# A change to a kernel

A Trainium2 kernel in raw Bass. Each change is traced through the code before it is run; then its result is given, and at the end why.

## The inputs

From the reference program:

~~~python
D_MODEL = 1024
BATCH = 1
SEQ = 256
DEPTH = 2
CHUNK = 64
HEAD_DIM = 64
H_A = 8
LEFT_CHUNKS = 8
REL_MAX = 256
H_B = 4
H_C = 8
H_IDX = 4
D_IDX = 64
TOPK_MAX = 256
H_X = 4
MEM_LEN = 256
D_FF = -(-8 * D_MODEL // (3 * 256)) * 256
QB = 128
ROPE_THETA = 10000.0
EPS = 1e-6
W_A = H_A * HEAD_DIM
W_B = H_B * 2 * HEAD_DIM
W_C = H_C * HEAD_DIM
IN_SPLITS = (W_A, W_A, W_A, W_B, W_B, W_B, W_C, W_C, W_C, H_IDX * D_IDX, D_IDX, H_IDX, 3 * D_MODEL)
N_IN = 3 * W_A + 3 * W_B + 3 * W_C + H_IDX * D_IDX + D_IDX + H_IDX + 3 * D_MODEL
REL_TABLE = CHUNK + REL_MAX
GRID_W = 64
CTX_LEN = 256
N_MOD = 9
RMS_EPS = 1e-6
GN_EPS = 1e-6
D_FF_2 = 2816
NA_HEADS = 8
NA_HEAD_DIM = 64
NA_WIDTH = NA_HEADS * NA_HEAD_DIM
WIN_R = 8
WIN_C = 16
HY_WIDTH = D_MODEL - NA_WIDTH
HY_BANDS = 8
HY_EMB = 1 + 2 * HY_BANDS
HY_ORDER = 64
HY_TARGET = 1e-2
HY_FAST_PCT = 0.3
HY_SLOW_PCT = 1.5
EVEN_IN = 3 * NA_WIDTH + 3 * HY_WIDTH
EVEN_CAT = NA_WIDTH + HY_WIDTH
RET_HEADS = 4
RET_CHUNK = 128
def setup_inputs(seed=0):
    out = dict(first_inputs(seed))
    for name, value in second_inputs(seed + 1).items():
        if name != "x":
            out[name + "_2"] = value
    return out
def setup_inputs(seed=0):
    import zlib
    import numpy as np
    out = dict(_drawn_inputs(seed))
    spreads = {}
    factors = {'norm_cross': 5.578,
     'mem_norm': 3.863,
     'na_q_gain_2': 8.0,
     'na_k_gain_2': 8.0,
     'na_rpb_2': 37.042,
     'hy_conv_b_2': 8.0,
     'hy_fb1_2': 7.221,
     'hy_fb2_2': 8.0,
     'hy_fb3_2': 5.084,
     'hy_freq_2': 8.0}
    for name, (base, spread) in spreads.items():
        noise = np.random.default_rng([zlib.crc32(name.encode()), seed]).standard_normal(out[name].shape)
        drawn = base * np.exp(spread * noise) if base else spread * noise
        out[name] = jnp.asarray(drawn.astype(out[name].dtype))
    for name, factor in factors.items():
        out[name] = (out[name] * factor).astype(out[name].dtype)
    return out
~~~

## The kernel

This version passes the check below. Parts that the changes do not touch are left out, as marked.

~~~python
import math
from contextlib import ExitStack
import numpy as np
import concourse.bass as bass
from concourse import mybir
F32 = mybir.dt.float32
F32R = mybir.dt.float32r
ALU = mybir.AluOpType
ACT = mybir.ActivationFunctionType
AX_X = mybir.AxisListType.X
P = 128
# ... lines 12 to 20 stand in the diff
    at, n = {}, 0
    for name, width in (
# ... lines 23 to 30 left out
COLS, NCOLS = column_layout()
# ... lines 32 to 48 left out
    pick = np.arange(128) % 32
# ... lines 50 to 52 left out
    pick = np.arange(128) % 64
    parts = []
# ... lines 55 to 65 left out
    wl = (f32(2.0 * math.pi) * np.arange(NT, dtype=f32)[:, None] / f32(NT)).astype(f32)
# ... lines 67 to 80 left out
class Engines:
    def __init__(self, names, sems):
        self.sems = sems
        self.queue = {n: [] for n in names}
        self.count = {n: 0 for n in sems}
        self.seen = {n: {} for n in names}
    def wait(self, eng, *after):
        stack = list(after)
        while stack:
# ... lines 90 to 96 left out
            if self.seen[eng].get(s, 0) < v:
                self.seen[eng][s] = v
                self.queue[eng].append(lambda e, s=s, v=v: e.wait_ge(self.sems[s], v))
    def op(self, eng, fn, *after):
        self.wait(eng, *after)
        self.count[eng] += 1
        self.queue[eng].append(lambda e: fn(e).then_inc(self.sems[eng], 1))
        return (eng, self.count[eng])
# ... lines 105 to 107 left out
    def dma(self, eng, sem, out, in_, *after):
        self.wait(eng, *after)
        self.count[sem] += 16
        self.queue[eng].append(lambda e: e.dma_start(out, in_).then_inc(self.sems[sem], 16))
        return (sem, self.count[sem])
# ... lines 113 to 116 left out
    def last(self):
        return [(n, self.count[n]) for n in ("pe", "dve", "act", "pool") if self.count[n]]
def build(nc, io, dbg=None):
    with ExitStack() as es:
# ... lines 121 to 137 stand in the diff
        E = Engines(names, sems)
        program(io, mem, banks, E, [], order, dbg)
        block = es.enter_context(nc.Block())
        for name, deco in (("sp", block.sync), ("act", block.scalar), ("pe", block.tensor), ("dve", block.vector), ("pool", block.gpsimd)):
            def run(e, name=name):
                for f in E.queue[name]:
                    f(e)
            deco(run)
def program(io, mem, banks, E, order, plan, dbg):
    X, A, AR = mem["X"], mem["A"], mem["AR"]
    base, ones, cols, small, epsc = (mem[n] for n in ("base", "ones", "cols", "small", "epsc"))
    next_dma = [0]
    def load(out, in_, *after, eng="act"):
        s = f"d{next_dma[0]}"
        next_dma[0] += 1
        return E.dma(eng, s, out, in_, *after)
    bank_free = [[] for _ in range(8)]
    bank_turn = {}
    def bank(group):
        k = bank_turn.get(group, 0)
        bank_turn[group] = k + 1
        return group[k % len(group)]
# ... lines 160 to 166 stand in the diff
    def op(eng, fn, *after):
        return E.op(eng, fn, *after)
# ... lines 169 to 175 left out
    def stt(out, in0, scalar, in1, op0, op1, *after):
        return op("dve", lambda e: e.scalar_tensor_tensor(out=out, in0=in0, scalar=scalar, in1=in1, op0=op0, op1=op1), *after)
    def tt(out, in0, in1, o, *after, eng="dve"):
        return op(eng, lambda e: e.tensor_tensor(out, in0, in1, o), *after)
    def ts(out, in0, s1, s2, op0, op1, *after):
        if s2 is None:
            return op("dve", lambda e: e.tensor_scalar(out, in0, s1, None, op0), *after)
        return op("dve", lambda e: e.tensor_scalar(out, in0, s1, s2, op0, op1), *after)
    def act(out, in_, fn, *after, **kw):
        return op("act", lambda e: e.activation(out, in_, fn, **kw), *after)
    def memset(out, v, *after, eng="pool"):
        return op(eng, lambda e: e.memset(out, v), *after)
    def mm(out, lhsT, rhs, start, stop, *after, mark=False):
        fn = lambda e: e.matmul(out, lhsT, rhs, start=start, stop=stop)
        if mark:
            return op("pe", fn, *after)
        E.quiet("pe", fn, *after)
    def turn(out, in_, *after):
        return op("pe", lambda e: e.transpose(out, in_, ident if in_.shape[0] == P else base[0:in_.shape[0], 0:in_.shape[0]]), *after)
    def split(v, hi, lo, *after):
        t = act(hi, v, ACT.Copy, *after)
        return [t, tt(lo, v, hi.bitcast(F32), ALU.subtract, t)]
# ... lines 198 to 201 left out
    class Pair:
# ... lines 203 to 205 left out
        def hi(self, c, a=0, b=None):
            return AR[:, self.h + c * self.T + a:self.h + c * self.T + (self.T if b is None else b)]
        def lo(self, c, a=0, b=None):
            return AR[:, self.l + c * self.T + a:self.l + c * self.T + (self.T if b is None else b)]
# ... lines 210 to 268 stand in the diff
        return mm(out, a[1], b[0], False, stop, mark=mark)
    pending = []
    def catch_up():
        todo = pending[:]
# ... lines 273 to 293 stand in the diff
                    if m == n // P - 1:
                        used(w, t)
                    yield
    def project_n(src, n0, ncols, x, toks, evacuate, group=PROJ):
        for b0 in range(0, ncols, 512):
            n = min(512, ncols - b0)
# ... lines 300 to 312 stand in the diff
                    if k0 + nk == x.n:
                        evacuate(b0 // 512, m, bs[m], t)
# ... lines 315 to 317 left out
    def run(*gens):
        for g in gens:
            for _ in g:
                pass
        catch_up()
    def chain(*gens):
        for g in gens:
            yield from g
    def pipeline(units, filler=None, per=0.0, side=None, last=True, every=1):
        live, units, owed, n = [], list(units), 0.0, 0
        while units or live:
            live = [u for u in live if next(u, StopIteration) is not StopIteration]
            if units:
                u = units.pop(0)
                next(u)
                live.append(u)
            n += 1
            if side is not None and n % every == 0:
                next(side, None)
            owed += per
            while filler is not None and owed >= 1:
                next(filler, None)
                owed -= 1
        if filler is not None and last:
            run(filler)
        catch_up()
    x3 = X[:, :].rearrange("p (c t) -> p c t", c=8)
# ... lines 345 to 355 left out
        E.wait(n, t_base, t_cols, t_ones, t_eps, t_x)
# ... lines 357 to 367 stand in the diff
        s3 = sc.rearrange("p (c s) -> p c s", s=2)
        free = []
        late = []
        for i in range(2):
# ... lines 372 to 385 stand in the diff
                        yield
# ... lines 387 to 393 stand in the diff
                        t = turn(banks[tb][:, 2 * m:2 * m + 2], r[:, m * P:(m + 1) * P], t, bank_free[tb] if m == 0 else None)
                    free[:] = [t]
# ... lines 396 to 404 left out
        yield
    filler = modulations()
# ... lines 407 to 419 stand in the diff
        k = 3 * j + 2
# ... lines 421 to 425 left out
    class Norm:
# ... lines 427 to 445 left out
        def finish(self, scale=1.0 / 1024):
# ... lines 447 to 451 left out
            self.t_rs = op("dve", lambda e: e.reciprocal(self.rs, self.rs), t)
# ... lines 453 to 466 stand in the diff
                        toks.append(act(u, u, ACT.Identity, t, scale=gs4[:, j, c, s:s + 1], bias=modt[i][:, 3 * j * 8 + c, s:s + 1]))
# ... lines 468 to 476 stand in the diff
            self.free = [[] for _ in range(n)]
            self.k = 0
        def get(self):
            i = self.k % self.n
            self.k += 1
            return i, A[:, self.off + i * self.size:self.off + (i + 1) * self.size], self.free[i]
# ... lines 483 to 493 left out
        i, pt, free = ptb.get()
# ... lines 495 to 500 left out
        toks = split(o, hi, lo, t)
# ... lines 502 to 504 left out
    def attention_unit(q, k, nk, vs, p0, hi, lo, pb, ptb, add=None, after=(), log=None, where=APART):
# ... lines 506 to 513 left out
        nm, rs, rr = (st[:, i:i + 1] for i in range(3))
# ... lines 515 to 525 left out
        pb.free[i] = [tr]
# ... lines 527 to 531 left out
        for kk in range(n):
            t = mm(o, vs[kk], pt[:, kk * P:(kk + 1) * P], kk == 0, kk == n - 1, t, bank_free[ob] if kk == 0 else None, mark=kk == n - 1)
        ptb.free[pi] = [t]
# ... lines 535 to 545 stand in the diff
    rope = A[:, ROPE:ROPE + 512]
    H1 = lambda: Pair(0, 2048, 8, NT)
    def first_block():
        t_rope = load(rope, io["k_rope"])
        mt = a3(17544, 8, NT)
        t_mem = load(mt, io["memT"])
# ... lines 552 to 557 stand in the diff
        for n in ("pool", "dve", "act"):
# ... lines 559 to 577 left out
    def add_x(scale, norm, dst=xl, T=NT):
        def f(m, b, t):
            t = stt(dst[:, m, :], banks[b][:, 0:T], scale, dst[:, m, :], ALU.mult, ALU.add, t)
            release(b, t)
            if norm is not None:
                norm.feed(m, dst[:, m, :], t)
        return f
    def next_norm(norm, x, pair, each=1, **kw):
        fill(2)
# ... lines 587 to 593 stand in the diff
        pb, ptb = Buffers(PB, 5, 256), Buffers(PT, 3, 256)
# ... lines 595 to 599 left out
        ox = Pair(hi, lo, 2, NT)
        for hd in range(4):
            r, p0 = hd // 2, hd % 2 * 64
            for t in range(2):
                s_ = slice(r * NT + t * P, r * NT + (t + 1) * P)
                units.append(attention_unit(
                    A[p0:p0 + 64, qx + s_.start:qx + s_.stop], xc[p0:p0 + 64, l * 4 + r, :], 256,
# ... lines 607 to 617 stand in the diff
        run(swiglu_in(io["w_gu"][l], h, hid, 0, 22, 15360, 8))
# ... lines 619 to 625 stand in the diff
        else:
            fill(2)
# ... lines 628 to 634 stand in the diff
        T = x.T
        bufs = Buffers(tmp, n_tmp, T)
        late = []
        for b0 in range(f0 * P, f1 * P, 512):
# ... lines 639 to 660 left out
            yield from project_t(w, half + b0, n, x, up, group=WIDE)
            late.pop()()
# ... lines 663 to 669 stand in the diff
            t_bias = memset(late_keys[0:64, :, o:o + 64], NEG, t_bias)
        rawb, tmpb = Buffers(RAWQ, 2, NT), Buffers(TMPQ, 1, NT)
        def plain(off, scale=1.0):
            def f(m, b, t):
                dst, src = A[:, off + m * NT:off + (m + 1) * NT], banks[b][:, 0:NT]
                release(b, act(dst, src, ACT.Copy, t, scale=scale) if m % 2 else ts(dst, src, scale, None, ALU.mult, None, t))
# ... lines 676 to 692 left out
        def values(off):
            def f(nb, m, b, t):
                release(b, copy(A[:, off + m * 512:off + (m + 1) * 512], banks[b][:, :], t))
            return f
        def indexer():
# ... lines 698 to 705 stand in the diff
                        first, last = kc == 0, kc == 7
                        fr = bank_free[bs[m]] if first else None
                        if m < 3:
                            if m < 2:
# ... lines 710 to 716 stand in the diff
                                s_ = (tk * P, (tk + 1) * P)
# ... lines 718 to 733 left out
        def twice(slot, ws, wt):
            out, toks = [], []
            for k, v in enumerate(ws):
                d = mem["split"][slot % SPLIT][:, 2048 * k + 1296:2048 * k + 1808].rearrange("p (c n) -> p c n", c=4)
                for s in range(2):
                    toks.append(copy(d[:, :, 64 * s:64 * s + 64], v[:, :, 256:320].bitcast(F32), wt, eng=("act", "dve")[k]))
                out.append(d)
            return out, toks
        def mm_mark():
            fn = E.queue["pe"].pop()
            E.count["pe"] += 1
            E.queue["pe"].append(lambda e: fn(e).then_inc(E.sems["pe"], 1))
            return ("pe", E.count["pe"])
        proj = {}
# ... lines 748 to 755 stand in the diff
        catch_up()
# ... lines 757 to 775 stand in the diff
                mask = A[:, MASK + (0 if t_ == 0 else 128):MASK + (128 if t_ == 0 else 384)]
# ... lines 777 to 821 left out
        def diff_unit(hd, t_):
# ... lines 823 to 835 left out
            i0, p0, f0 = pb.get()
            i1, p1, f1 = pb.get()
            p0, p1 = p0[:, 0:nk], p1[:, 0:nk]
            ta = act(p0, s2[:, 0, :], ACT.Exp, t, f0, bias=nm[:, 0:1], accum_out=rs[:, 0:1])
            tb = act(p1, s2[:, 1, :], ACT.Exp, f1, bias=nm[:, 1:2], accum_out=rs[:, 1:2])
            release(b, tb)
# ... lines 842 to 848 stand in the diff
            pi, pt, tr, t = transposed(p0, nk, ptb, t, BESIDE[1])
            pb.free[i0] = [tr]
            yield
            ob = bank(BESIDE[2])
            for m in range(t_ + 1):
                t = mm(banks[ob][:, 0:P], A[:, v + m * 512 + hd * P:v + m * 512 + (hd + 1) * P], pt[:, m * P:(m + 1) * P],
                       m == 0, m == t_, t, bank_free[ob] if m == 0 else None, mark=m == t_)
            ptb.free[pi] = [t]
# ... lines 857 to 871 stand in the diff
        t_sq = act(sq, ob, ACT.Square)
# ... lines 873 to 875 left out
        for br in "ac":
# ... lines 877 to 890 left out
        Y, TG = 7168, 9216
        py = Pair(11264, 13312, 8, NT)
        y = lambda m: A[:, Y + m * NT:Y + (m + 1) * NT]
        gb = Buffers(TG, 8, NT)
        ty = {}
        subln_done = False
        for nb in range(2):
            for br, name in enumerate("acb"):
# ... lines 899 to 920 left out
                if not subln_done:
                    subln()
# ... lines 923 to 933 stand in the diff
            for s in range(T // NT):
                v = x3[:, m, s * NT:(s + 1) * NT]
                sc = modt[i][:, k * 8 + m, s:s + 1] if half is None else half[:, m:m + 1]
                r = stt(v, banks[b][:, s * NT:(s + 1) * NT], sc, v, ALU.mult, ALU.add, t)
            release(b, r)
            if norm is not None:
                norm.feed(m, x3[:, m, 0:T], r)
        return f
    def ffn(i, k, w_in, w_out, h, norm):
        T = h.T
# ... lines 944 to 950 stand in the diff
        NM, SQB, RSB = 24576, 25088, 26112
# ... lines 952 to 980 left out
        E.wait("dve", ts(qg, cl("q_gain"), 0.125, None, ALU.mult, None))
        run(project_t(w, 0, 512, h, normed(QA, qg)))
        run(project_t(w, 512, 512, h, normed(KA, cl("k_gain"))))
        def values(nb, m, b, t):
            release(b, copy(A[:, VA + m * 512:VA + (m + 1) * 512], banks[b][:, :], t))
        run(project_n(w, 1024, 512, h, 4, values))
        def conv(off, k):
            def f(m, b, t):
                ch = 4 * k + m
                d = A[:, off + m * 512:off + (m + 1) * 512]
                d3 = d.rearrange("p (s t) -> p s t", s=2)
                u3 = banks[b][:, :].rearrange("p (s t) -> p s t", s=2)
                t = act(d, banks[b][:, :], ACT.Identity, t, scale=cl("conv_w", 12 + ch), bias=cl("conv_b", ch))
                t = stt(d3[:, :, 1:NT], u3[:, :, 0:NT - 1], cl("conv_w", ch), d3[:, :, 1:NT], ALU.mult, ALU.add, t)
                t = stt(d3[:, :, 0:NT - 1], u3[:, :, 1:NT], cl("conv_w", 24 + ch), d3[:, :, 0:NT - 1], ALU.mult, ALU.add, t)
                release(b, t)
# ... lines 997 to 1004 left out
        for hd in range(8):
            r, p0 = hd // 2, hd % 2 * 64
            for t_ in range(4):
                lat = t_ < 2
                k0 = 0 if lat else 256
                nk = 512 if lat else 256
                s_ = slice(r * 512 + t_ * P, r * 512 + (t_ + 1) * P)
                units.append(attention_unit(
                    A[p0:p0 + 64, QA + s_.start:QA + s_.stop], A[p0:p0 + 64, KA + r * 512 + k0:KA + r * 512 + 512], nk,
                    [A[:, VA + m * 512 + hd * 64:VA + m * 512 + hd * 64 + 64] for m in range(0 if lat else 2, 4)], p0,
# ... lines 1015 to 1021 stand in the diff
        ZT = VV
        t_dft = load(A[:, DFT:DFT + 2048], io["k_dft"], E.last())
        t_win = load(A[:, WIN:WIN + 1024], io["k_win"], E.last())
        t_fw = [load(A[0:17, FW:FW + 256], io["k_emb"], E.last()),
                load(A[0:17, FW + 256:FW + 320], io["hy_fw1_2"][0], E.last()),
# ... lines 1027 to 1033 stand in the diff
                t = turn(banks[b][:, m * P:(m + 1) * P], A[:, X1 + m * 512 + s_ * P:X1 + m * 512 + (s_ + 1) * P], bank_free[b] if m == 0 else None)
            release(b, copy(A[:, ZT + s_ * 512:ZT + (s_ + 1) * 512], banks[b][:, :], t))
# ... lines 1036 to 1038 left out
        for n in range(3):
# ... lines 1040 to 1052 left out
            for cst in TWO_PI_PARTS:
                t = stt(arg, kq, -cst, arg, ALU.mult, ALU.add, t)
            t = ts(arg, arg, 3.1415925, -3.1415925, ALU.min, ALU.max, t)
# ... lines 1056 to 1062 stand in the diff
            bf, bb = bank(PROJ), bank(PROJ)
# ... lines 1064 to 1078 left out
        HC = lambda k, m: A[:, HS + (k * 2 + m) * 512:HS + (k * 2 + m + 1) * 512]
# ... lines 1080 to 1090 left out
        E.fence()
# ... lines 1092 to 1098 stand in the diff
            tys = []
            for f in range(2):
                src = lambda m, s_=s_: A[:, ZT + (2 * s_ + m) * 512:ZT + (2 * s_ + m + 1) * 512]
                tc_ = forward(src, 0, f, zz(0, f))
# ... lines 1103 to 1110 left out
            for m in range(4):
# ... lines 1112 to 1123 left out
                toks = split(cv, cat2.hi(m, s_ * NT, (s_ + 1) * NT), cat2.lo(m, s_ * NT, (s_ + 1) * NT), t)
# ... lines 1125 to 1127 left out
        both = Pair(0, 0, 8, 512)
# ... lines 1129 to 1135 stand in the diff
        AX = SG
        t_ax = load(A[:, AX:AX + 1024], io["k_axial"], E.last())
# ... lines 1138 to 1163 left out
        def values(nb, m, b, t):
            release(b, copy(A[:, VR + m * 2048 + nb * 512:VR + m * 2048 + (nb + 1) * 512], banks[b][:, :], t))
# ... lines 1166 to 1172 stand in the diff
            t2 = stt(A[:, SG + m * NT:SG + (m + 1) * NT], th, 1.0, banks[b][:, 0:NT], ALU.add, ALU.mult, t1, turned)
            release(b, t2)
            gb.free[j] = [t2]
        run(project_t(w, 4096, 2048, h, gates, a=0, b_=NT))
        lg = mem["lgs"][:, 0:8]
        v = [mem["lgs"][:, 8 * k + 8:8 * k + 16] for k in range(6)]
        lo = cl("logit", 0, 8)
# ... lines 1180 to 1194 left out
        DC = lambda k: A[:, k * 512:(k + 1) * 512]
        t_dc = load(A[:, 0:3072], io["k_decay"], E.last())
# ... lines 1197 to 1203 stand in the diff
        e2_free = []
        def decay(hd):
            M = A[:, MT + (hd % 2) * 1024:MT + (hd % 2) * 1024 + 1024]
# ... lines 1207 to 1218 left out
        def retention_head(hd):
# ... lines 1220 to 1248 left out
            for qt in range(2):
# ... lines 1250 to 1265 stand in the diff
            for qt in range(2):
                jy, y, ty_ = ys[qt]
# ... lines 1268 to 1270 left out
                YB.free[jy] = [t]
# ... lines 1272 to 1277 stand in the diff
        for k in range(4):
            toks = split(A[:, SG + k * 1024:SG + (k + 1) * 1024], AR[:, VR + k * 1024:VR + (k + 1) * 1024],
                         AR[:, VR + 4096 + k * 1024:VR + 4096 + (k + 1) * 1024])
            for c in range(4):
                out.toks[4 * k + c] = toks
# ... lines 1283 to 1289 stand in the diff
        dump("first")
        E.fence()
        norm = Norm(NORM2, 512)
# ... lines 1293 to 1316 left out
        if dbg is not None and name in dbg:
# ... lines 1318 to 1324 left out
    E.wait("act", load(io["outT"], xl, E.last()))
# ... lines 1326 to 1371 left out
    io = {n: nc.dram_tensor(n, a.shape, F32, kind="ExternalInput").ap() for n, a in arrays.items()}
# ... lines 1373 to 1377 left out
~~~

## The check

Each version is built for the chip and then run in the instruction-level simulator with its race detector on. The run must end, and the outputs must be finite and agree with the reference within bounds. A version can fail by a data race, a semaphore race, a deadlock, NaN or inf, wrong values, a read of memory that it has not written, or a refusal by the build. The simulator fills memory that was never written with NaN and refuses most reads of bytes that still belong to an earlier tile.

## Change 1, to the kernel above

~~~diff
--- before.py
+++ after.py
@@ -12,9 +12,9 @@
 NT = 256
 EPS = 1e-6
 NEG = -1e30
-RAW, SPLIT = 3, 3
+RAW, SPLIT, MODS = 5, 3, 4
 AHEAD = 2
-ARENA = 28168
+ARENA = 27136
 OFF_Q = {"a": 0, "b": 1536, "c": 3072}
 OFF_QI, OFF_KI, OFF_WI, OFF_G = 4608, 4864, 4928, 4932
 def column_layout():
@@ -121,17 +121,18 @@
         def sb(name, n, parts=P, dt=F32):
             return es.enter_context(nc.sbuf_tensor(name, [parts, n], dt))
         mem = {"X": sb("X", 8 * 512)}
-        mem["raw"] = [sb(f"raw{i}", 4 * 512) for i in range(RAW)]
+        mem["raw"] = [sb(f"raw{i}", 2 * 512) for i in range(RAW)]
+        mem["mod"] = [sb(f"mod{i}", 512) for i in range(MODS)]
         mem["split"] = [sb(f"split{i}", 2 * 4 * 512, dt=F32R) for i in range(SPLIT)]
         for name, n in (("base", 512), ("ones", 128), ("cols", NCOLS), ("small", 512), ("epsc", 1),
-                        ("mods", 288), ("gsc", 48), ("lgs", 64), ("mrow", 512)):
+                        ("mods", 288), ("gsc", 48), ("lgs", 96), ("mrow", 512)):
             mem[name] = sb(name, n)
         with nc.sbuf_tensor("A", [P, ARENA], F32) as A:
             mem["A"] = A
         mem["AR"] = sb("AR", ARENA, dt=F32R)
         banks = [es.enter_context(nc.psum_tensor(f"bank{i}", [P, 512], F32)) for i in range(8)]
         names = ["pe", "dve", "act", "pool", "sp"]
-        sem_names = ["pe", "dve", "act", "pool"] + [f"w{i}" for i in range(RAW)] + [f"d{i}" for i in range(40)]
+        sem_names = ["pe", "dve", "act", "pool"] + [f"w{i}" for i in range(RAW)] + [f"m{i}" for i in range(MODS)] + [f"d{i}" for i in range(40)]
         sems = {n: es.enter_context(nc.semaphore("s_" + n)) for n in sem_names}
         order = []
         program(io, mem, banks, Engines(names, sems), order, None, dbg)
@@ -160,7 +161,8 @@
     def release(b, *toks):
         bank_free[b] = list(toks)
     PROJ, ROT, STAT, MODP = (0, 1, 2, 3), (4, 5), (6,), (7,)
-    BESIDE, APART = ((4, 5), (6,), (7,)), ((4, 5, 2), (6, 3), (0, 1))
+    BESIDE, APART = ((3, 4, 5), (6,), (7,)), ((4, 5, 2), (6, 3), (0, 1))
+    FEW = (0, 1, 2)
     WIDE = (0, 1, 2, 3, 4, 5, 6)
     ALL = tuple(range(8))
     flip = [0]
@@ -210,59 +212,65 @@
         def all(self):
             return [t for c in self.toks for t in c]
     asked = [0]
-    loaded, ready = {}, {}
-    raw_free, split_free = {}, {}
-    n_split = [0]
-    at_load, at_split = [0], [0]
+    halves = []
+    toks_of, raw_free, split_free = {}, {}, {}
+    at_load, at_split, listed = [0], [0], [0]
+    def list_halves(upto):
+        blocks = plan if plan is not None else order
+        while listed[0] < min(upto, len(blocks)):
+            nk = blocks[listed[0]][2]
+            step = nk if nk < 3 else (nk + 1) // 2
+            halves.extend((listed[0], c, min(step, nk - c)) for c in range(0, nk, step))
+            listed[0] += 1
     def block_of(i):
         return plan[i] if plan is not None else order[i]
-    def raw_view(i):
-        src, k0, nk, n0, n, parts = block_of(i)
-        return mem["raw"][i % RAW][:, 0:nk * n].rearrange("p (c n) -> p c n", c=nk)
-    def load_block(i):
-        src, k0, nk, n0, n, parts = block_of(i)
-        loaded[i] = E.dma("sp", f"w{i % RAW}", raw_view(i),
-                          src[k0 * P:(k0 + nk) * P, n0:n0 + n].rearrange("(c p) n -> p c n", p=P), raw_free.get(i - RAW))
-    def split_block(i):
-        src, k0, nk, n0, n, parts = block_of(i)
-        if not parts:
-            ready[i] = (raw_view(i), None, loaded[i], None)
-            return
-        j = n_split[0]
-        n_split[0] += 1
-        s = mem["split"][j % SPLIT]
-        hi = s[:, 0:nk * n]
-        lo = s[:, 2048:2048 + nk * n]
-        v = mem["raw"][i % RAW][:, 0:nk * n]
-        toks = split(v, hi, lo, loaded[i], split_free.get(j - SPLIT))
-        raw_free[i] = toks
-        ready[i] = (hi.rearrange("p (c n) -> p c n", c=nk), lo.rearrange("p (c n) -> p c n", c=nk), toks, j)
-    def weights(src, k0, nk, n0, n, parts=True):
-        i = asked[0]
-        asked[0] += 1
-        order.append((src, k0, nk, n0, n, parts))
-        last = i if plan is None else len(plan) - 1
+    def raw_view(q):
+        i, c0, nc = halves[q]
+        return mem["raw"][q % RAW][:, 0:nc * block_of(i)[4]]
+    def load_half(q):
+        i, c0, nc = halves[q]
+        src, k0, nk, n0, n = block_of(i)
+        k0 += c0
+        return E.dma("sp", f"w{q % RAW}", raw_view(q).rearrange("p (c n) -> p c n", c=nc),
+                     src[k0 * P:(k0 + nc) * P, n0:n0 + n].rearrange("(c p) n -> p c n", p=P), raw_free.get(q - RAW))
+    loaded = {}
+    def split_half(q):
+        i, c0, nc = halves[q]
+        n = block_of(i)[4]
+        s = mem["split"][i % SPLIT]
+        toks = split(raw_view(q), s[:, c0 * n:(c0 + nc) * n], s[:, 2048 + c0 * n:2048 + (c0 + nc) * n],
+                     loaded[q], split_free.get(i - SPLIT))
+        raw_free[q] = toks
+        for c in range(c0, c0 + nc):
+            toks_of[i, c] = toks
+    def prepare(upto):
+        list_halves(upto + 3)
         while True:
-            if at_load[0] <= min(i + AHEAD + RAW, last) and (at_load[0] < RAW or at_load[0] - RAW in raw_free):
-                load_block(at_load[0])
+            q = at_load[0]
+            if q < len(halves) and (q < RAW or q - RAW in raw_free):
+                loaded[q] = load_half(q)
                 at_load[0] += 1
                 continue
-            j = at_split[0]
-            if j <= min(i + AHEAD, last) and j < at_load[0]:
-                if not block_of(j)[5] or n_split[0] < SPLIT or n_split[0] - SPLIT in split_free:
-                    split_block(j)
+            q = at_split[0]
+            if q < at_load[0] and halves[q][0] <= upto:
+                i = halves[q][0]
+                if i < SPLIT or i - SPLIT in split_free:
+                    split_half(q)
                     at_split[0] += 1
                     continue
             break
-        return (i,) + ready[i]
+    def weights(src, k0, nk, n0, n, ahead=AHEAD):
+        i = asked[0]
+        asked[0] += 1
+        order.append((src, k0, nk, n0, n))
+        prepare(i + ahead)
+        s = mem["split"][i % SPLIT]
+        hi, lo = (s[:, o:o + nk * n].rearrange("p (c n) -> p c n", c=nk) for o in (0, 2048))
+        return i, hi, lo, [toks_of[i, c] for c in range(nk)]
     def used(w, tok):
-        i, hi, lo, toks, j = w
-        if lo is None:
-            raw_free[i] = [tok]
-        else:
-            split_free[j] = [tok]
-    def k_groups(k0, k1):
-        return [(k, min(4, k1 - k)) for k in range(k0, k1, 4)]
+        split_free[w[0]] = [tok]
+    def k_groups(k0, k1, n=4):
+        return [(k, min(n, k1 - k)) for k in range(k0, k1, n)]
     def mm3(out, a, b, start, stop, *after, mark=False):
         mm(out, a[0], b[0], start, False, *after)
         mm(out, a[0], b[1], False, False)
@@ -273,21 +281,25 @@
         pending.clear()
         for f in todo:
             f()
-    def project_t(src, n0, ncols, x, evacuate, c0=0, c1=None, a=0, b_=None, group=PROJ, row0=0):
+    def project_t(src, n0, ncols, x, evacuate, c0=0, c1=None, a=0, b_=None, group=PROJ, row0=0, wide=512, hurry=False):
         c1 = x.n if c1 is None else c1
         T = (x.T if b_ is None else b_) - a
-        for b0 in range(0, ncols, 512):
-            n = min(512, ncols - b0)
+        for b0 in range(0, ncols, wide):
+            n = min(wide, ncols - b0)
             bs = [bank(group) for _ in range(n // P)]
-            for k0, nk in k_groups(c0, c1):
-                w = weights(src, row0 + k0, nk, n0 + b0, n)
-                i, wh, wl, wt, _ = w
+            for k0, nk in k_groups(c0, c1, 2048 // wide):
+                last_block = b0 + n == ncols and k0 + nk == c1
+                w = weights(src, row0 + k0, nk, n0 + b0, n, 1 if hurry and last_block else AHEAD)
+                i, wh, wl, wt = w
                 for m in range(n // P):
                     for c in range(nk):
                         first, last = k0 + c == c0, k0 + c == c1 - 1
                         m_ = slice(m * P, (m + 1) * P)
                         t = mm3(banks[bs[m]][:, 0:T], (wh[:, c, m_], wl[:, c, m_]), (x.hi(k0 + c, a, b_), x.lo(k0 + c, a, b_)),
-                                first, last, wt, x.toks[k0 + c], bank_free[bs[m]] if first else None, mark=c == nk - 1)
+                                first, last, wt[c], x.toks[k0 + c], bank_free[bs[m]] if first else None, mark=c == nk - 1)
+                        if c % 4 == 3 and c < nk - 1:
+                            catch_up()
+                            yield
                     catch_up()
                     if k0 + nk == c1:
                         evacuate(b0 // P + m, bs[m], t)
@@ -300,13 +312,13 @@
             bs = [bank(group) for _ in range(toks)]
             for k0, nk in k_groups(0, x.n):
                 w = weights(src, k0, nk, n0 + b0, n)
-                i, wh, wl, wt, _ = w
+                i, wh, wl, wt = w
                 for m in range(toks):
                     for c in range(nk):
                         first, last = k0 + c == 0, k0 + c == x.n - 1
                         s_ = (m * P, (m + 1) * P)
                         o, xh, xl = banks[bs[m]][:, 0:n], x.hi(k0 + c, *s_), x.lo(k0 + c, *s_)
-                        mm(o, xh, wh[:, c, :], first, False, wt, x.toks[k0 + c], bank_free[bs[m]] if first else None)
+                        mm(o, xh, wh[:, c, :], first, False, wt[c], x.toks[k0 + c], bank_free[bs[m]] if first else None)
                         mm(o, xh, wl[:, c, :], False, False)
                         t = mm(o, xl, wh[:, c, :], False, last, mark=c == nk - 1)
                     catch_up()
@@ -357,11 +369,19 @@
     modt = [mem["mods"][:, 144 * i:144 * i + 144].rearrange("p (n s) -> p n s", s=2) for i in range(2)]
     gs4 = mem["gsc"][:, :].rearrange("p (j c s) -> p j c s", j=3, s=2)
     mod_done = [0, None]
-    holds = [False, False]
+    holding = [False]
+    mod_loaded, mod_used = {}, {}
+    def mod_load(q):
+        while len(mod_loaded) < min(288, q + MODS):
+            k = len(mod_loaded)
+            i, nb, c = k // 144, k // 8 % 18, k % 8
+            mod_loaded[k] = E.dma("sp", f"m{k % MODS}", mem["mod"][k % MODS][:, :],
+                                  io["w_mod_2"][i][c * P:(c + 1) * P, nb * 512:(nb + 1) * 512], mod_used.get(k - MODS))
+        return mod_loaded[q]
     def modulations():
         cc = cl("c", 0, 16)
-        sc = mem["lgs"][:, 0:16]
-        th = mem["lgs"][:, 16:32]
+        sc = mem["lgs"][:, 64:80]
+        th = mem["lgs"][:, 80:96]
         t = act(th, cc, ACT.Tanh, scale=0.5)
         t = stt(th, th, 1.0, cc, ALU.add, ALU.mult, t)
         t_c = ts(sc, th, 0.5, None, ALU.mult, None, t)
@@ -372,14 +392,11 @@
             for nb in range(18):
                 b = MODP[0]
                 for c in range(8):
-                    if c % 4 == 0:
-                        w = weights(io["w_mod_2"][i], c, 4, nb * 512, 512, parts=False)
-                    t = mm(banks[b][0:2, :], s3[:, c, :], w[1][:, c % 4, :], c == 0, c == 7,
-                           w[3], t_c, bank_free[b] if c == 0 else None, mark=True)
-                    holds[:] = [True, True]
-                    if c % 4 == 3:
-                        used(w, t)
-                        holds[0] = False
+                    q = (i * 18 + nb) * 8 + c
+                    t = mm(banks[b][0:2, :], s3[:, c, :], mem["mod"][q % MODS][:, :], c == 0, c == 7,
+                           mod_load(q), t_c, bank_free[b] if c == 0 else None, mark=True)
+                    mod_used[q] = t
+                    holding[0] = True
                     if c == 3 and late:
                         late.pop()()
                     if c < 7:
@@ -387,7 +404,7 @@
                 r = mem["mrow"][0:2, :]
                 t = copy(r, banks[b][0:2, :], t, free, eng="act")
                 release(b, t)
-                holds[1] = False
+                holding[0] = False
                 def finish(i=i, nb=nb, r=r, t=t):
                     tb = bank(STAT)
                     for m in range(4):
@@ -407,13 +424,12 @@
     def fill(n):
         for _ in range(n):
             next(filler, None)
-    def settle(k=0):
-        while holds[k]:
+    def settle():
+        while holding[0]:
             next(filler)
     def modulation(i, j):
         while mod_done[0] < 18 * i + 6 * (j + 1):
             next(filler)
-        settle()
         g = cl("norm_gain", (i * 3 + j) * 8, 8)
         for s in range(2):
             t = stt(gs4[:, j, :, s], modt[i][:, (3 * j + 1) * 8:(3 * j + 2) * 8, s], 1.0, g, ALU.add, ALU.mult, mod_done[1], ("act", E.count["act"]))
@@ -453,14 +469,21 @@
         def apply(self, x, pair, gain=None, mod=None, out=None, each=0):
             T = self.T
             free = [[], []]
+            first = {}
+            def scaled(c):
+                v = self.tmp[c % 2] if out is None else out(c)
+                if mod is None:
+                    t = stt(v, x[:, c, :], gain[:, c:c + 1], self.rs, ALU.mult, ALU.mult, self.t_rs, free[c % 2])
+                else:
+                    t = tt(v, x[:, c, :], self.rs, ALU.mult, self.t_rs, free[c % 2])
+                first[c] = v, t
+            scaled(0)
             for c in range(8):
-                k = c % 2
-                v = self.tmp[k] if out is None else out(c)
-                if mod is None:
-                    t = stt(v, x[:, c, :], gain[:, c:c + 1], self.rs, ALU.mult, ALU.mult, self.t_rs, free[k])
-                else:
+                if c < 7:
+                    scaled(c + 1)
+                v, t = first[c]
+                if mod is not None:
                     i, j = mod
-                    t = tt(v, x[:, c, :], self.rs, ALU.mult, self.t_rs, free[k])
                     toks = []
                     for s in range(T // NT):
                         u = v[:, s * NT:(s + 1) * NT]
@@ -468,9 +491,8 @@
                     t = toks
                 if pair is not None:
                     pair.toks[c] = split(v, pair.hi(c), pair.lo(c), t)
-                    free[k] = pair.toks[c]
+                    free[c % 2] = pair.toks[c]
                 fill(each)
-            return t
     class Buffers:
         def __init__(self, off, n, size):
             self.off, self.n, self.size = off, n, size
@@ -535,11 +557,11 @@
         out_pair(o, hi, lo, ob, t, log)
     QKV = {"a": (4096, 5120, 6144), "b": (7168, 8192, 9216), "c": (10240, 11264, 12288)}
     QI, KI, WI, MASK = 13312, 13824, 14080, 14088
-    SC, IT = 27400, 27656
+    SC, IT = 19592, 19848
     BIAS = 14472
     OTP = {"a": (17544, 18568), "b": (19592, 20616), "c": (21640, 22664)}
     OB32 = 4096
-    LAM = 27016
+    LAM = 20360
     PB, PT = 23688, 24968
     ROPE, RAWQ, TMPQ = 25736, 26248, 26760
     NORM1 = 23688
@@ -552,6 +574,7 @@
         nx = Norm(NORM1, NT)
         for c in range(8):
             nx.feed(c, xl[:, c, :])
+        prepare(0)
         nx.finish()
         h = H1()
         nx.apply(xl, h, cl("norm_mix", 0, 8))
@@ -587,7 +610,6 @@
         norm.finish()
         fill(3)
         norm.apply(x, pair, each=each, **kw)
-        settle()
     def layer_one(l, h, memory, keep_memory):
         h = mixing(l, h, memory, keep_memory)
         qx, hi, lo = 4096, 5120, 5632
@@ -607,11 +629,10 @@
                     [xc[:, l * 4 + 2 + m, hd * 64:hd * 64 + 64] for m in range(2)], p0,
                     AR[p0:p0 + 64, hi + s_.start:hi + s_.stop], AR[p0:p0 + 64, lo + s_.start:lo + s_.stop], pb, ptb, log=log))
         pipeline(units, filler, 1.0, last=False)
-        settle()
         ox.toks = [log, log]
         E.fence()
         nf = Norm(NORM1, NT)
-        run(project_t(io["w_o_x"][l], 0, 1024, ox, add_x(1.0, nf), group=WIDE))
+        run(project_t(io["w_o_x"][l], 0, 1024, ox, add_x(1.0, nf), group=WIDE, hurry=True))
         h = H1()
         next_norm(nf, xl, h, gain=cl("norm_ffn", 8 * l, 8))
         hid = Pair(4096, 9728, 22, NT)
@@ -619,7 +640,7 @@
         nn = Norm(NORM1, NT)
         if l == 1:
             t_ctx[0] = load(xc, io["ctxT"], E.last())
-        run(project_t(io["w_down"][l], 0, 1024, hid, add_x(0.5, nn), group=WIDE))
+        run(project_t(io["w_down"][l], 0, 1024, hid, add_x(0.5, nn), group=WIDE, hurry=True))
         if l == 0:
             h = H1()
             next_norm(nn, xl, h, gain=cl("norm_mix", 8, 8))
@@ -628,7 +649,6 @@
             nn.finish()
             fill(3)
             nn.apply(xl, None, cl("final_norm", 0, 8), out=lambda c: xl[:, c, :], each=1)
-            settle()
         return h
     t_ctx = [None]
     def swiglu_in(w, x, hid, f0, f1, tmp, n_tmp, half=2816):
@@ -663,7 +683,6 @@
     def mixing(l, h, memory, keep_memory):
         w_in = io["w_in"][l]
         t_rel = load(A[:, BIAS:BIAS + 3072], io["rel"][l], E.last())
-        t_lv = load(A[:, LAM:LAM + 256], io["p_lam"][l], E.last())
         t_bias = t_rel
         late_keys = A[:, BIAS:BIAS + 3072].rearrange("p (h k) -> p h k", h=8)
         for o in (64, 320):
@@ -698,8 +717,8 @@
             bs = [bank(PROJ) for _ in range(4)]
             for k0, nk in k_groups(0, 8):
                 w = weights(w_in, k0, nk, OFF_QI, 324)
-                i, wh, wl, wt, slot = w
-                dups, td = twice(slot, (wh, wl), wt)
+                i, wh, wl, wt = w
+                dups, td = twice(i, (wh, wl), wt)
                 for m in range(4):
                     for c in range(nk):
                         kc = k0 + c
@@ -710,7 +729,7 @@
                                 a = wh[:, c, m * P:(m + 1) * P], wl[:, c, m * P:(m + 1) * P]
                             else:
                                 a = tuple(v[:, c, :] for v in dups)
-                            t = mm3(banks[bs[m]][:, 0:NT], a, (h.hi(kc), h.lo(kc)), first, last, wt if m < 2 else td, h.toks[kc], fr, mark=c == nk - 1)
+                            t = mm3(banks[bs[m]][:, 0:NT], a, (h.hi(kc), h.lo(kc)), first, last, wt[c] if m < 2 else td, h.toks[kc], fr, mark=c == nk - 1)
                         else:
                             for tk in range(2):
                                 o = banks[bs[m]][:, 4 * tk:4 * tk + 4]
@@ -748,8 +767,9 @@
         for br in "abc":
             f = plain if br == "a" else rotary
             o = OFF_Q[br]
-            proj[br] = chain(project_t(w_in, o, 512, h, f(QKV[br][0], 0.125)), project_t(w_in, o + 512, 512, h, f(QKV[br][1])),
-                             project_n(w_in, o + 1024, 512, h, 2, values(QKV[br][2])))
+            how = {"group": PROJ} if br == "a" else {"group": FEW, "wide": 256}
+            proj[br] = chain(project_t(w_in, o, 512, h, f(QKV[br][0], 0.125), **how), project_t(w_in, o + 512, 512, h, f(QKV[br][1]), **how),
+                             project_n(w_in, o + 1024, 512, h, 2, values(QKV[br][2]), group=how["group"]))
         for _ in chain(indexer(), proj["a"]):
             if memory is not None:
                 next(memory, None)
@@ -757,19 +777,12 @@
         if keep_memory is not None:
             keep_memory()
         E.fence()
-        lv = A[:, LAM:LAM + 256].rearrange("p (a b c) -> p a b c", a=2, b=2)
-        prod = A[:, LAM + 256:LAM + 384].rearrange("p (a c) -> p a c", a=2)
+        t_lv = load(A[:, LAM:LAM + 256], io["p_lam"][l], E.last())
         lam = mem["lgs"][:, 32:38]
-        t = tt(prod, lv[:, :, 0, :], lv[:, :, 1, :], ALU.mult, t_lv)
-        t_prod = op("dve", lambda e: e.tensor_reduce(lam[:, 0:2], prod, AX_X, ALU.add), t)
-        t = act(lam[:, 2:4], lam[:, 0:2], ACT.Exp, t_prod)
-        t = tt(lam[:, 4:5], lam[:, 3:4], lam[:, 2:3], ALU.subtract, t)
         lam_init = 0.8 - 0.6 * math.exp(-0.3 * l)
-        t_lam = ts(lam[:, 5:6], lam[:, 4:5], -lam_init, None, ALU.add, None, t)
-        nlam = lam[:, 5:6]
         masks = []
         def selection():
-            work_free = [t_prod]
+            work_free = []
             for t_ in range(2):
                 nk = P * (t_ + 1)
                 sc = A[:, SC:SC + nk]
@@ -842,7 +855,7 @@
             yield
             t = op("dve", lambda e: e.reciprocal(rr, rs), ta, tb)
             t2 = act(p0, p0, ACT.Copy, t, scale=rr[:, 0:1])
-            t3 = ts(s1, rr[:, 1:2], nlam, None, ALU.mult, None, t, t_lam)
+            t3 = ts(s1, rr[:, 1:2], lam[:, 5:6], None, ALU.mult, None, t, t_lam)
             t = stt(p0, p1, s1, p0, ALU.mult, ALU.add, t2, t3)
             pb.free[i1] = [t]
             yield
@@ -857,15 +870,21 @@
             o = OB32 + hd * NT + t_ * P
             t = copy(A[:, o:o + P], banks[ob][:, 0:P], t, eng="act")
             release(ob, t)
-        settle(1)
+        settle()
         pick = selection()
-        pipeline(branch_units("a"), proj["b"], 24 / 21, side=pick, every=2)
+        pipeline(branch_units("a"), proj["b"], 20 / 22, side=pick, every=2)
         E.fence()
-        pipeline([diff_unit(hd, t) for hd in range(4) for t in range(2)], proj["c"], 24 / 12, side=pick)
+        lv = A[:, LAM:LAM + 256].rearrange("p (a b c) -> p a b c", a=2, b=2)
+        prod = A[:, LAM + 256:LAM + 384].rearrange("p (a c) -> p a c", a=2)
+        t = tt(prod, lv[:, :, 0, :], lv[:, :, 1, :], ALU.mult, t_lv)
+        t_prod = op("dve", lambda e: e.tensor_reduce(lam[:, 0:2], prod, AX_X, ALU.add), t)
+        t = act(lam[:, 2:4], lam[:, 0:2], ACT.Exp, t_prod)
+        t = tt(lam[:, 4:5], lam[:, 3:4], lam[:, 2:3], ALU.subtract, t)
+        t_lam = ts(lam[:, 5:6], lam[:, 4:5], -lam_init, None, ALU.add, None, t)
+        pipeline([diff_unit(hd, t) for hd in range(4) for t in range(2)], proj["c"], 20 / 12, side=pick)
         run(pick)
         E.fence()
         pipeline(branch_units("c"), filler, 1.0, last=False)
-        settle()
         ob = A[:, OB32:OB32 + 1024]
         sq, rs = A[:, 5120:6144], A[:, 6144:7168]
         E.fence()
@@ -923,11 +942,11 @@
                     subln_done = True
                 run(project_t(io["w_up_" + name][l], nb * 512, 512, po[name], up, group=WIDE))
         nc_ = Norm(NORM1, NT)
-        run(project_t(io["w_out"][l], 0, 1024, py, add_x(0.5, nc_), group=WIDE))
+        run(project_t(io["w_out"][l], 0, 1024, py, add_x(0.5, nc_), group=WIDE, hurry=True))
         h = H1()
         next_norm(nc_, xl, h, gain=cl("norm_cross", 8 * l, 8))
         return h
-    NORM2 = 24576
+    NORM2 = 23552
     H2 = lambda: Pair(0, 4096, 8, 512)
     def add_mod(i, k, T, norm, half=None):
         def f(m, b, t):
@@ -944,7 +963,7 @@
         for f0, f1 in ((0, 12), (12, 22)):
             hid = Pair(8192, 14336, f1 - f0, T)
             run(swiglu_in(w_in, h, hid, f0, f1, 20480, 6))
-            run(project_t(w_out, 0, 1024, hid, add_mod(i, k, T, norm if f1 == 22 else None), row0=f0, group=WIDE))
+            run(project_t(w_out, 0, 1024, hid, add_mod(i, k, T, norm if f1 == 22 else None), row0=f0, group=WIDE, hurry=f1 == 22))
     def even(i, h, norm):
         w = io["even_in_2"][0]
         QA, KA, VA, X0, X1, VV, BI = 8192, 10240, 12288, 14336, 16384, 18432, 20480
@@ -1015,7 +1034,6 @@
                     AR[p0:p0 + 64, OHI + s_.start:OHI + s_.stop], AR[p0:p0 + 64, OLO + s_.start:OLO + s_.stop], pb, ptb,
                     add=bi[:, hd * 2 + t_, :] if lat else None, log=log))
         pipeline(units, filler, 1.0, last=False)
-        settle()
         E.fence()
         DFT, FIL, FW, HB, WIN, WB = 0, 2048, 8192, 9664, 10688, 11712
         HS, CHI, CLO, CT = 20480, 22528, 24576, 26624
@@ -1027,7 +1045,7 @@
                 load(A[0:64, FW + 320:FW + 384], io["hy_fw2_2"][0], E.last()),
                 load(A[0:64, FW + 384:FW + 448], io["hy_fw3_2"][0], E.last()),
                 load(A[0:64, FW + 448:FW + 448 + 1024], io["hy_fw4_2"][0], E.last())]
-        settle(1)
+        settle()
         for s_ in range(4):
             b = bank(ALL)
             for m in range(4):
@@ -1056,7 +1074,7 @@
             t = act(hn, arg, ACT.Sin, t)
             prev = hn
             fill(3)
-        settle(1)
+        settle()
         win = a3(WIN, 2, 512)
         fw4 = A[0:64, FW + 448:FW + 448 + 1024]
         for m in range(2):
@@ -1092,7 +1110,7 @@
         ZS, YS, TP = 8192, 10240, 12288
         cat = Pair(OHI, OLO, 4, 512)
         cat2 = Pair(CHI, CLO, 4, 512)
-        ctb = Buffers(CT, 4, NT)
+        ctb = Buffers(CT, 2, NT)
         for s_ in range(2):
             zz = lambda k, f: A[:, ZS + (k * 2 + f) * 512:ZS + (k * 2 + f + 1) * 512]
             yy = lambda k, f: A[:, YS + (k * 2 + f) * 512:YS + (k * 2 + f + 1) * 512]
@@ -1129,7 +1147,7 @@
         both.hi = lambda c, a=0, b=None: (cat.hi(c) if c < 4 else cat2.hi(c - 4))
         both.lo = lambda c, a=0, b=None: (cat.lo(c) if c < 4 else cat2.lo(c - 4))
         both.toks = [log] * 4 + cat2.toks
-        run(project_t(io["even_out_2"][0], 0, 1024, both, add_mod(i, 5, 512, norm), group=WIDE))
+        run(project_t(io["even_out_2"][0], 0, 1024, both, add_mod(i, 5, 512, norm), group=WIDE, hurry=True))
     def odd(i, h, norm):
         w = io["ret_in_2"][0]
         QR, KR, VR, SG = 8192, 10240, 14336, 22528
@@ -1166,7 +1184,7 @@
         run(project_t(w, 0, 1024, h, queries, a=0, b_=NT))
         run(project_t(w, 1024, 1024, h, keys))
         run(project_n(w, 2048, 2048, h, 4, values))
-        gb = Buffers(SG + 4096, 4, 256)
+        gb = Buffers(SG + 4096, 2, 256)
         def gates(m, b, t):
             j, th, fr = gb.get()
             t1 = act(th, banks[b][:, 0:NT], ACT.Tanh, t, fr, scale=0.5)
@@ -1197,7 +1215,7 @@
         e2 = A[:, 3072:3584]
         MT = 3584
         ATB = Buffers(5632, 6, 256)
-        OB, YB = Buffers(SG + 4096, 2, 512), Buffers(7168, 2, 512)
+        OB, YB = Buffers(0, 2, 512), Buffers(7168, 2, 512)
         S_B, O_B, T_B = (0, 1, 2), (3, 4, 5), (6, 7)
         mt_free = [[], []]
         decays = {}
@@ -1250,16 +1268,18 @@
                 b, t = norm_[qt]
                 st = stat(6)
                 su, sq, mu, mq, va, rs = (st[:, k:k + 1] for k in range(6))
-                jo, o, fo = OB.get()
+                jo, _, fo = OB.get()
+                o = x3[:, 2 * jo:2 * jo + 2, NT:512]
                 jy, y, fy = YB.get()
-                ta = act(o, banks[b][:, :], ACT.Copy, t, fo, accum_out=su)
+                ta = act(o, banks[b][:, :].rearrange("p (a t) -> p a t", a=2), ACT.Copy, t, fo, accum_out=su)
                 mu_t = ts(mu, su, 1.0 / 512, None, ALU.mult, None, ta)
                 tc_ = ts(o, o, mu, None, ALU.subtract, None, mu_t)
                 release(b, ta)
-                tq = act(y, o, ACT.Square, tc_, fy, accum_out=sq)
+                y3 = y.rearrange("p (a t) -> p a t", a=2)
+                tq = act(y3, o, ACT.Square, tc_, fy, accum_out=sq)
                 tv = act(rs, sq, ACT.Sqrt, tq, bias=epsc[:, 0:1], scale=1.0 / 512)
                 tv = op("dve", lambda e, rs=rs: e.reciprocal(rs, rs), tv)
-                ty_ = ts(y, o, rs, None, ALU.mult, None, tv, tq)
+                ty_ = ts(y3, o, rs, None, ALU.mult, None, tv, tq)
                 OB.free[jo] = [ty_]
                 ys.append((jy, y, ty_))
             yield
@@ -1272,6 +1292,7 @@
                 sg = a3(SG + hd * 4 * NT, 4, NT)[:, :, qt * P:(qt + 1) * P]
                 t = tt(sg, sg, banks[tb][:, :].rearrange("p (m t) -> p m t", m=4), ALU.mult, t)
                 release(tb, t)
+        settle()
         pipeline([retention_head(hd) for hd in range(4)])
         E.fence()
         out = Pair(VR, VR + 4096, 16, NT)
@@ -1283,7 +1304,7 @@
         hm = stat(8)
         t_hm = ts(hm, modt[i][:, 40:48, 0], 0.5, None, ALU.mult, None)
         E.wait("dve", t_hm)
-        run(project_t(io["ret_out_2"][0], 0, 1024, out, add_mod(i, 5, NT, norm, half=hm), group=WIDE))
+        run(project_t(io["ret_out_2"][0], 0, 1024, out, add_mod(i, 5, NT, norm, half=hm), group=WIDE, hurry=True))
     def second_block():
         for n in ("act", "dve"):
             E.wait(n, t_ctx[0])
~~~

### Trace

1. Hunks in order.
- Constants: `RAW` 3→5, `MODS = 4`, `ARENA` 28168→27136.
- Allocation: `raw` tiles halved, four `mod` tiles, `lgs` 64→96, semaphores `m0..m3`.
- Banks: `BESIDE[0]` becomes (3,4,5); `FEW` is (0,1,2).
- Weight stream: half-block loads and splits, `prepare`, `hurry`, `wide`.
- `project_t`, `project_n`: per-chunk tokens and a yield inside a block.
- Modulations: own DMA ring, `holding`, `sc`/`th` moved to `lgs` 64:96.
- `Norm.apply`: scaling one chunk ahead, return value removed.
- Offsets: `SC`, `IT`, `LAM`, `NORM2`.
- `mixing`: lambda load and arithmetic moved; `work_free` starts empty.
- `even`/`odd`: smaller `ctb`, `gb`; `OB` moved into X; settles changed.

2. Space, in fp32 per partition, where `A` and `AR` share bytes because `A` leaves its context first. Before: 4096+6144+12288+512+128+512+1+288+48+64+512+28168 = 52761 plus NCOLS. After: 4096+5120+2048+12288+512+128+512+1+288+48+96+512+27136 = 52785 plus NCOLS. That is 211140 bytes plus 4·NCOLS against about 208 KiB, so NCOLS may reach about 420. Its body is left out; growth is 96 bytes. The visible column uses (16, 48, several of 8 to 16, 36, 12) are well short of that.

3. Do arena views exceed 27136? `TMPQ` ends at 27016. `RSB` is 26112 and its length is hidden. `ctb` is 26624+512 = 27136. `gb` is 22528+4096+512 = 27136. `ffn` temporaries are 20480+6·512 = 23552, exactly `NORM2`. The norm gets 3584 floats, or seven rows of 512; previously it had 3592. The bodies of Norm and of the even attention buffers are left out. Every printed end lands on or under the bound.

4. Half blocks: nk=4, n=512 gives step 2, 1024 floats, exactly one raw tile. With nk=3 the halves are 2 and 1. With wide=256, nk=8, step 4 gives 1024 floats. The indexer has 2·324 = 648. The split tile holds 8·256 = 2048 per side, and `twice` ends at 1808. All fit.

5. Raw ring: can a `w` semaphore have two DMAs in flight? Load 5 uses `w0` and waits for `raw_free[0]`, the ACT and DVE split tokens. ACT waited on `loaded[0]` at 16 first, so only then does `w0` go towards 32. The same holds for q=12 on `w2` after split 7. The last loads follow the same rule through `q - RAW in raw_free`.

6. Could `toks_of[i, c]` be missing? In the second pass the `prepare` calls up to block 0 load halves 0 to 4, split them and free slots for more; blocks 0 to 2 need no split release. At block 3, `i - SPLIT in split_free` needs `used` on block 0. Indexer and memory generators alternate, but of these only the indexer draws weights, so three slots cover it. In the pipelines only one projection draws weights, since modulations no longer do. `prepare(0)` in the planless pass sees an empty `order` and does nothing; in the second pass it lists three blocks. `hurry` only delays a split and the loads behind it.

7. Mod ring: `mod_load(0)` loads 0..3 with no wait. At q=1, load 4 looks up `mod_used.get(0)`, already set by the first matmul. At q=100, load 103 waits for matmul 99. At q=284 the bound 288 stops it. The matmul before reuse waited for the same `m` semaphore, so increments are ordered. Every wait on the shared SP queue names an operation emitted earlier, hence no cycle arises from mixing the rings.

8. `FEW` with wide=256: Q takes banks (0,1),(2,0), K takes (1,2),(0,1), V takes (2,0). Rotary evacuation may be pending for one m. Bank 0 is reused at Q's second block m=1, after the intervening `catch_up`. K's first bank 1 was last used two evacuations earlier. The yield at c=3 leaves an accumulation open in a bank that `BESIDE` excludes. `wt[3]` and `wt[4]` come from different halves, both waited before use.

9. `ROT` and the old `BESIDE[0]` were equal tuples; now they are not. Could rotary take a score bank still in use? In `diff_unit` the bank is released right after the exponentials, with no printed yield between `pb.get()` and `release`; earlier lines are left out. The new key adds no kind of overlap. The hidden part cannot be settled further.

10. Bank 7: `holding` is true from the first matmul until `release(b, t)`. `settle()` precedes pipeline "a", which needs `BESIDE[2]`, precedes the `ALL` loop and the window matmuls, and now precedes retention with `T_B` = (6,7). The removed `settle(0)` calls protected raw weight tiles, which the filler no longer holds; old `settle(0)` also could stop with bank 7 open. `WIDE` and `APART` omit 7.

11. `Norm.apply`: at c=1, `scaled(2)` writes `tmp[0]` after `free[0]`, set by split 0 in the previous trip. At c=6, `scaled(7)` waits on split 5. The in-place final output uses distinct chunks. Printed callers ignore the return value.

12. `sc` and `th` at 64:96 avoid lambda at 32:38 and the odd scratch up to 56. In `odd`, `o` is X chunks 2jo, 2jo+1, columns 256:512, two slots of 512. Only `xl` is stored at the end, and `add_mod(i, 5, NT, ...)` touches the first half. ACT and DVE see [P,2,256] on both sides, fp32, legal for PSUM reads. `OB.free` orders slot reuse.

13. `SC` 19592..19848, `IT` 19848..20360, `LAM` 20360..20744 lie in `OTP["b"]`. Branch b's result stays in `OB32` until `subln`, after the fences. The memory input ends at 19592. The lambda load now follows `E.fence()` with `E.last()`, ordering it behind earlier compute reads.

14. Why did `work_free` begin with `t_prod`? That token ends the reads of `LAM`. If the work buffer lies over `LAM`, the empty list lets selection write over `p_lam` during pipeline "a", racing with the load and spoiling lambda. Selection's body is left out. The printed scratch `IT` has 512 floats, room for a 256-column work row, so overlap is not shown. This is the main open doubt.

15. `t_lam` is assigned before the diff pipeline starts its generators; `lam[:, 5:6]` is written by DVE and consumed after waiting on `t_lam`. `prod` ends at 20744, clear of `SC` and `IT`.

16. Weighing: the rings, bank rotation and offsets close on printed lines. The riskiest access is the early lambda load beside selection; the disjoint offsets `SC, IT = 19592, 19848` and `LAM = 20360` close it as far as printed. A race there would be the first fault if the hidden work row uses `LAM`. The forecast is a pass with that reservation.

Verdict before the run: it passes the check (chance of passing: 66 in 100).

### Result

The version passed the check.

## Why change 1 passed

A near version failed with a data race:

~~~text
RaceCondition: Single-core race (core 0)
WRITE(AR) without proper synchronization with prior op WRITE(A) that updates s_d6 to 16, but this WRITE only waited on s_d6 >= 0. The prior op is SDMA packets on HWDGE queue of Activation (qActDynamicHW) engines 0,1,2,3,4,5,6,7,8,9,10,11,12,13,14,15 (#5 on engine 0).
Prior Instruction I-2801 : ACT DMACopy out=[dt.float32@A_set+20360:[[27136, 128], [1, 256]]] in=[dt.float32@p_lam_set:[[256, 128], [1, 256]]] queue=qActDynamicHW mode=Copy oob_is_err=True cce_op=AluOpType.bypass single_packet=False ant_dge_precooked=True  update:S[s_d6]+=16
[cut]
~~~

From that version to this one (the hunks that bear on the fault; 4 others are left out):

~~~diff
--- before.py
+++ after.py
@@ -684,5 +684,4 @@
         w_in = io["w_in"][l]
         t_rel = load(A[:, BIAS:BIAS + 3072], io["rel"][l], E.last())
-        t_lv = load(A[:, LAM:LAM + 256], io["p_lam"][l], E.last())
         t_bias = t_rel
         late_keys = A[:, BIAS:BIAS + 3072].rearrange("p (h k) -> p h k", h=8)
@@ -779,17 +778,10 @@
             keep_memory()
         E.fence()
-        lv = A[:, LAM:LAM + 256].rearrange("p (a b c) -> p a b c", a=2, b=2)
-        prod = A[:, LAM + 256:LAM + 384].rearrange("p (a c) -> p a c", a=2)
+        t_lv = load(A[:, LAM:LAM + 256], io["p_lam"][l], E.last())
         lam = mem["lgs"][:, 32:38]
-        t = tt(prod, lv[:, :, 0, :], lv[:, :, 1, :], ALU.mult, t_lv)
-        t_prod = op("dve", lambda e: e.tensor_reduce(lam[:, 0:2], prod, AX_X, ALU.add), t)
-        t = act(lam[:, 2:4], lam[:, 0:2], ACT.Exp, t_prod)
-        t = tt(lam[:, 4:5], lam[:, 3:4], lam[:, 2:3], ALU.subtract, t)
         lam_init = 0.8 - 0.6 * math.exp(-0.3 * l)
-        t_lam = ts(lam[:, 5:6], lam[:, 4:5], -lam_init, None, ALU.add, None, t)
-        nlam = lam[:, 5:6]
         masks = []
         def selection():
-            work_free = [t_prod]
+            work_free = []
             for t_ in range(2):
                 nk = P * (t_ + 1)
@@ -883,4 +875,11 @@
         pipeline(branch_units("a"), proj["b"], 20 / 22, side=pick, every=2)
         E.fence()
+        lv = A[:, LAM:LAM + 256].rearrange("p (a b c) -> p a b c", a=2, b=2)
+        prod = A[:, LAM + 256:LAM + 384].rearrange("p (a c) -> p a c", a=2)
+        t = tt(prod, lv[:, :, 0, :], lv[:, :, 1, :], ALU.mult, t_lv)
+        t_prod = op("dve", lambda e: e.tensor_reduce(lam[:, 0:2], prod, AX_X, ALU.add), t)
+        t = act(lam[:, 2:4], lam[:, 0:2], ACT.Exp, t_prod)
+        t = tt(lam[:, 4:5], lam[:, 3:4], lam[:, 2:3], ALU.subtract, t)
+        t_lam = ts(lam[:, 5:6], lam[:, 4:5], -lam_init, None, ALU.add, None, t)
         pipeline([diff_unit(hd, t) for hd in range(4) for t in range(2)], proj["c"], 20 / 12, side=pick)
         run(pick)
~~~

The easiest place to break was the `p_lam` load, because `LAM` moved to 20360, inside `OTP["b"]` and in bytes that `A` and `AR` share. The near version issued it at the top of `mixing`, before the indexer, branch "a" and the memory generator ran. Its first wait on the DMA was the lambda multiply, after `E.fence()`. The message names the load at `A_set+20360` (width 256, `s_d6`) and a WRITE(AR) that waited only for `s_d6 >= 0`.

The message does not print the AR writer. It is likely a split made by the memory work before the fence, whose lines are left out.

The passing version issues `t_lv = load(A[:, LAM:LAM + 256], io["p_lam"][l], E.last())` after `keep_memory()` and `E.fence()`. Every compute write emitted earlier is then waited for. `tt(prod, ..., t_lv)` waits for the DMA after pipeline "a" and before the diff pipeline. In the passing kernel before change 1, `LAM` was 27016, away from these buffers.

The deciding rule comes from the message and the code: an access to bytes that such a DMA writes needs a wait from which the DMA's completion follows, and `last()` lists only pe, dve, act and pool. The Trainium skill agrees that only the full increment of 16 shows that the data landed.

On a chip. No chip run of this version is shown, and a pass in the simulator leaves that open.

The trace in hindsight. The pass was reached, with the central risk only partly explained. Step 13 decided it: "The lambda load now follows `E.fence()` with `E.last()`". It spoke of earlier compute reads and did not ask what the load's old place would have met, namely a write of `AR` over `LAM`. Step 16 then put the risk beside selection and credited the disjoint offsets.

The sums 52761, 52785 and 211140 recount correctly.

Steps 2, 3, 6, 9, 13 and 14 rested partly on left-out lines. The pass settles, for the simulator only, that the build had space, that block tokens existed, and that step 14's empty `work_free` gave no race. Selection's body stays unprinted.

To carry over. When a DMA destination moves into bytes that other phases write through an aliased tensor, list every reader and writer that follows the load's issue without a wait from which its completion follows, and check that the load is issued after the earlier readers and writers have finished.
